# A change to a kernel

A Trainium2 kernel in raw Bass. Each change is traced through the code before it is run; then its result is given, and at the end why.

## The inputs

From the reference program:

~~~python
D_MODEL = 1024
BATCH = 1
SEQ = 256
DEPTH = 2
GRID_W = 64
CTX_LEN = 256
N_MIXERS = 4
HEAD_DIM = 64
ATTN_SCALE = HEAD_DIM ** -0.5
ROPE_THETA = 10000.0
NORM_EPS = 1e-6
Q_BLOCK = 128
N_MOD = 6
DA_HEADS = D_MODEL // (2 * HEAD_DIM)
NA_HEADS = D_MODEL // HEAD_DIM
NA_ROWS_MAX = 8
NA_COLS = 16
LRU_WIDTH = D_MODEL
LRU_BLOCK = 256
LRU_BLOCKS = LRU_WIDTH // LRU_BLOCK
LRU_CONV = 4
LRU_C = 8.0
GQA_Q_HEADS = D_MODEL // HEAD_DIM
GQA_KV_HEADS = GQA_Q_HEADS // 4
D_FF = 4 * D_MODEL
N_FOX = 6
N_DSA = 5
N_SB = 5
N_IDX_HEADS = 8
IDX_DIM = 64
TOPK_MAX = 256
N_MEM = 256
N_CA_HEADS = 4
CA_HEAD_DIM = 128
D_FF_2 = 2816
N_BRANCH = 3
HALF_STEP = 0.5
FGATE_BIAS_OFFSET = 3.0
FOX_W = N_FOX * HEAD_DIM
DSA_W = N_DSA * HEAD_DIM
SB_W = N_SB * HEAD_DIM
CA_W = N_CA_HEADS * CA_HEAD_DIM
IN_SPLITS = (3 * FOX_W, N_FOX, 3 * DSA_W, N_IDX_HEADS * IDX_DIM, IDX_DIM, N_IDX_HEADS, 3 * SB_W, N_BRANCH * D_MODEL)
_drawn_inputs = setup_inputs
def setup_inputs(seed=0):
    out = dict(first_inputs(seed))
    for name, value in second_inputs(seed + 1).items():
        if name != "x":
            out[name + "_2"] = value
    return out
def setup_inputs(seed=0):
    import zlib
    import numpy as np
    out = dict(_drawn_inputs(seed))
    spreads = {}
    factors = {'norm1_g': 6.374,
     'norm2_g': 3.005,
     'a_q_norm_g': 8.0,
     'a_k_norm_g': 8.0,
     'a_lambda_q1': 4.54,
     'a_lambda_k1': 5.833,
     'a_lambda_q2': 4.504,
     'a_lambda_k2': 5.464,
     'a_subln_g': 5.749,
     'b_q_norm_g': 8.0,
     'b_k_norm_g': 8.0,
     'b_rpb': 8.0,
     'ffn1_norm_2': 4.157,
     'mix_norm_2': 2.883,
     'b_fgate_2': 49.704,
     'ca_norm_2': 8.0,
     'mem_norm_2': 8.0,
     'ffn2_norm_2': 5.457,
     'final_norm_2': 7.895}
    for name, (base, spread) in spreads.items():
        noise = np.random.default_rng([zlib.crc32(name.encode()), seed]).standard_normal(out[name].shape)
        drawn = base * np.exp(spread * noise) if base else spread * noise
        out[name] = jnp.asarray(drawn.astype(out[name].dtype))
    for name, factor in factors.items():
        out[name] = (out[name] * factor).astype(out[name].dtype)
    return out
~~~

## The kernel

This version passes the check below. Parts that the changes do not touch are left out, as marked.

~~~python
import math
from contextlib import ExitStack
import numpy as np
import concourse.bass as bass
from concourse import mybir
F32 = mybir.dt.float32
F32R = mybir.dt.float32r
I32 = mybir.dt.int32
ALU = mybir.AluOpType
ACT = mybir.ActivationFunctionType
P = 128
D = 1024
KT = D // P
S = 256
CTX = slice(0, S)
LAT = slice(S, 2 * S)
ALL = slice(0, 2 * S)
# ... lines 18 to 58 left out
def _rows():
    n = 0
    for name, count in (("norm1", 16), ("norm2", 16), ("bmod", 96), ("ffn1", 16), ("mix", 16),
# ... lines 62 to 68 left out
def constant_pack():
    parts = []
    def put(name, a):
        full = np.zeros((P, a.shape[1]), np.float32)
        full[: a.shape[0]] = a
        CONST[name] = (sum(x.shape[1] for x in parts), a.shape[1])
# ... lines 75 to 89 left out
    put("cos", np.cos(ang.astype(np.float32)).T[pair])
    put("sin", np.sin(ang.astype(np.float32)).T[pair])
# ... lines 92 to 124 left out
        assert key not in self.where, key
# ... lines 126 to 133 left out
    def nth(self, key):
        return self.where[key] + 1
# ... lines 136 to 146 left out
def units(kind):
    if kind == "diff":
        return [(h, t, 512 if t >= 2 else 256) for h in range(DA_HEADS) for t in (2, 3, 0, 1)]
    if kind == "mem":
        return [(h, t, 256) for h in range(CA_HEADS) for t in range(2)]
    return [(h, t, P * (t + 1)) for h in range(N_FOX + N_DSA) for t in range(2)]
MASK_FROM = 3
NEAR_STEPS = [(pair, t) for pair in range(NA_HEADS // 2) for t in range(2)]
def head_norm(i, lag):
    h, rest = divmod(i - lag, 4)
    return h if rest == 0 and 0 <= h < DA_HEADS else None
def stick_step(i, lag):
    h, rest = divmod(i - lag, 2)
    return h if rest == 0 and 0 <= h < N_SB else None
# ... lines 161 to 166 stand in the diff
    if i < STICK_FROM:
        return i
    j = STICK_FROM + (i - STICK_FROM) // 2
    return j if (i - STICK_FROM) % 2 == 0 and j < LATE_GATES else None
def search_part(i):
    if i < 4:
        return 0, i, 4
    return (1, i - 4, 8) if i < STICK_FROM else None
def modulation_step(i):
    places = (0, 1, 3, 5, 6)
    n = QK_MOD + i // 8 * 5 + (places.index(i % 8) if i % 8 in places else -99)
    return n if QK_MOD <= n < LATER_MOD else None
MOD_GROUPS = ((0, FIRST_MOD), (FIRST_MOD, 16), (FIRST_MOD + 16, 16), (FIRST_MOD + 32, 8))
# ... lines 180 to 182 left out
def modulation_group(n):
    return next((g, n - first) for g, (first, count) in enumerate(MOD_GROUPS) if first <= n < first + count)
HEAD_NORM_STEPS = 4 * DA_HEADS + 9
NORMS = ([("n1", 0), ("n2", 0), ("n1", 1), ("n2", 1), ("nm",)]
         + [key for l in range(DEPTH) for key in ((("f", l, 1), "n"), ("mix", l), ("ca", l), (("f", l, 2), "n"))] + [("fin",)])
POOLED = [(("f", l, which), "n") for l in range(DEPTH) for which in (1, 2)] + [("fin",)]
OUT_SPLITS = (4 * DA_HEADS + 2, 4 * DA_HEADS + 6)
def program(nc, I, out):
    ctx = ExitStack()
    with ctx:
# ... lines 193 to 195 left out
        def over(name, shape, at, dt=F32):
            where[name] = at
            return nc.alloc_sbuf_tensor_at(name, shape, dt, offset=at)
        def place(name, shape, dt=F32):
            t = over(name, shape, here[0], dt)
            here[0] += (4 * int(np.prod(shape[1:])) + 31) // 32 * 32
# ... lines 202 to 220 left out
        con = place("con", [P, PACK.shape[1]])
# ... lines 222 to 253 left out
        def C(name):
            a, n = CONST[name]
            return con[:, a:a + n]
# ... lines 257 to 280 left out
        def own_rows(h):
            return slice(h % 2 * HEAD, h % 2 * HEAD + HEAD)
# ... lines 283 to 289 left out
        def backward(x):
            return bass.AP(tensor=x.tensor, offset=x.offset + P - 1, ap=[list(x.ap[0]), [P, x.shape[1] // P], [-1, P]])
# ... lines 292 to 311 left out
        a_full, a_free = sem("a_full"), sem("a_free")
        v_full, v_free = sem("v_full"), sem("v_free")
        A, V = Pool(pa, a_full, a_free), Pool(pv, v_full, v_free)
# ... lines 315 to 379 left out
        WHOLE = slice(0, P)
        def block_of(tiles, width, *parts, split=True):
            blocks.append((split, tiles, width, parts))
        def columns(w, c0, n, split=True):
            tiles = w.shape[0] // P
# ... lines 385 to 423 left out
        def head_out(w, heads, last=slice(0, HEAD)):
# ... lines 425 to 430 left out
        def second_weights(l):
# ... lines 432 to 455 left out
            head_out(I["w_sb_out_2"][l], N_SB, slice(HEAD, P))
# ... lines 457 to 492 left out
        def wide_queries(key, j):
            return (2 * j, 2 * j + 1) if key[0][0] == "dsa" and j < N_DSA // 2 else ()
# ... lines 495 to 500 left out
        def stick_place(h):
            if h == N_SB - 1:
                return slice(HEAD, P), O_AT["dsa"] + N_DSA // 2
            return slice(h % 2 * HEAD, h % 2 * HEAD + HEAD), O_AT["sb"] + h // 2
# ... lines 505 to 509 left out
        def put_rows(name, src):
            r, n = ROWS[name], src.shape[0]
# ... lines 512 to 516 left out
        for name, key in (("norm1", "norm1_g"), ("norm2", "norm2_g"), ("bmod", "b_mod"), ("ffn1", "ffn1_norm_2"),
                          ("mix", "mix_norm_2"), ("ca", "ca_norm_2"), ("mem", "mem_norm_2"), ("ffn2", "ffn2_norm_2"),
# ... lines 519 to 521 left out
        for name, key in (("aq", "a_q_norm_g"), ("ak", "a_k_norm_g"), ("bq", "b_q_norm_g"), ("bk", "b_k_norm_g")):
# ... lines 523 to 531 left out
        def _(pe):
            seen = Seen()
            state = {"block": 0, "raw": 0, "split": 0, "used": 0}
            def mm(o, lhsT, rhs, start, stop, full=None):
                m = nc.tensor.matmul(o, lhsT=lhsT, rhs=rhs, start=start, stop=stop)
                if full is not None:
                    m.then_inc(full, 1)
            def turn(o, x, full=None):
                m = nc.tensor.transpose(o, x, C("ident"))
                if full is not None:
# ... lines 542 to 556 left out
            def used(pool, key, block=None):
                done[state["block"] if block is None else block] = (pool.full, pool.nth(key))
            def passes(o, a, b, first, last):
                for j, (x, y) in enumerate(((a[0], b[1]), (a[1], b[0]), (a[0], b[0]))):
                    m = nc.tensor.matmul(o, lhsT=x, rhs=y, start=first and j == 0, stop=last and j == 2)
# ... lines 562 to 571 left out
            def group(pool, key, o, pairs):
# ... lines 573 to 575 left out
                for i, (a, b, ready) in enumerate(pairs):
                    if ready is not None:
# ... lines 578 to 584 left out
            def quarters(at, rows=lambda k: slice(0, P)):
                return lambda k: (quarter(HTh, at(k))[rows(k), :], quarter(HTl, at(k))[rows(k), :])
            def linear(pool, key, n0, offsets, x, N, ready=False, rows=lambda k: slice(0, P), tile_ready=lo_ready,
                       between=lambda k: None, wide=(P, P, P, P)):
                wh, wl = split_slot()
                tiles = wh.shape[1]
# ... lines 591 to 622 left out
            LAT_TOKS = [slice(S + t * P, S + (t + 1) * P) for t in range(2)]
            X_TOKS = [(X_AT, t) for t in range(2)]
            CTX_TOKS = [slice(t * P, (t + 1) * P) for t in range(2)]
            def norm(key, tcols):
                N = tcols.stop - tcols.start
                if key in POOLED:
                    group(A, key, lambda b: b[:, 0:N],
                          [(C("ones")[:, 0:P], squares(0)[:, 0:N],
                            lambda: pe.wait_ge(sum_ready, seen.more(sum_ready, KT - 2))),
                           (C("ones")[:, 0:P], squares(KT - 1)[:, 0:N],
                            lambda: pe.wait_ge(sq_ready, seen.more(sq_ready, KT)))])
                    return
                group(A, key, lambda b: b[:, 0:N],
                      [(C("ones")[:, 0:P], squares(k)[:, 0:N], lambda: pe.wait_ge(sq_ready, seen.more(sq_ready)))
# ... lines 637 to 644 left out
            def turn_rows(key, rows):
                if V.taken():
                    pe.wait_ge(v_free, V.taken())
                n = rows.shape[0]
                m = nc.tensor.transpose(V.take(key)[:, 0:n], rows, C("ident")[0:n, 0:n])
# ... lines 650 to 662 left out
            def fold_group(g):
                pe.wait_ge(mod_copied, g + 1)
                if A.taken():
                    pe.wait_ge(a_free, A.taken())
# ... lines 667 to 689 left out
            def attention(tag, kind, todo, scores, values, dv, o_rows, also=lambda i: None, behind=lambda i: None):
                for i in range(len(todo) + 3):
                    if i < len(todo):
                        for m in range(2 if kind == "diff" else 1):
                            pairs = scores(*todo[i], m)
                            if V.taken():
                                pe.wait_ge(v_free, V.taken())
                            b = V.take((tag, "S", i, m))
                            for j, (q, k, *where) in enumerate(pairs):
                                last = j == len(pairs) - 1
                                mm(b[:, where[0] if where else slice(0, todo[i][2])], q, k, j == 0, last,
                                   v_full if last else None)
                    if i:
                        behind(i - 1)
                    if 0 <= i - 2 < len(todo):
                        u = i - 2
                        n = todo[u][2] // P
                        pe.wait_ge(pn_ready, seen.more(pn_ready))
                        if A.taken():
                            pe.wait_ge(a_free, A.taken())
                        b = A.take((tag, "T", u))
                        src = Pb[:, u % 3 * 2, :]
                        for t in range(n):
                            turn(b[:, t * P:(t + 1) * P], src[:, t * P:(t + 1) * P], a_full if t == n - 1 else None)
                    if i >= 3:
                        u = i - 3
                        h, qt, nk = todo[u]
                        pe.wait_ge(a_free, A.nth((tag, "T", u)))
                        r = o_rows(h)
                        group(V, (tag, "O", u), lambda b: b[r, 0:P],
                              [(values(h, t), PT[:, u % 2, t * P:(t + 1) * P], None) for t in range(nk // P)])
                    also(i)
                behind(len(todo) + 2)
            def sub(h):
                return slice(h % 2 * HEAD, h % 2 * HEAD + HEAD)
            def plain_scores(q, k):
                return lambda h, t, n, m: [(q[sub(h), h // 2, t * P:(t + 1) * P], k[sub(h), h // 2, 0:n])]
            def near_attention(tag):
                for s in range(len(NEAR_STEPS) + 3):
# ... lines 729 to 735 left out
                    if 0 <= s - 2 < len(NEAR_STEPS):
                        for m in range(2):
                            ready = pn_ready if m else dv_ready
                            pe.wait_ge(ready, seen.more(ready))
                            if A.taken():
                                pe.wait_ge(a_free, A.taken())
# ... lines 742 to 745 left out
                    if s >= 3:
                        pair, t = NEAR_STEPS[s - 3]
                        pe.wait_ge(a_free, A.nth((tag, "T", s - 3, 1)))
# ... lines 749 to 757 left out
            def first_layer(i):
# ... lines 759 to 764 left out
                for j in range(order + 2):
# ... lines 766 to 781 left out
                    if 0 <= j - 1 < order:
                        c = tiles[j - 1][1]
                        n = c.stop - c.start
                        pe.wait_ge(a_free, A.nth(("qk", i, j - 1)))
                        group(A, ("qs", i, j - 1), lambda b: b[:, 0:n], [(C("block"), SQ[:, (j - 1) % 2, 0:n], None)])
                    if j >= order:
                        tokens_major(A, ("v", i, j - order), split_slot(), CTX_TOKS + LAT_TOKS)
                    if j >= 2 and i == 0:
                        pe.wait_ge(qn_ready, seen.more(qn_ready))
                        group(V, ("qr", i, j - 2), lambda b: b[:, 0:S], [(C("pairs"), tiles[j - 2][0][:, LAT], None)])
# ... lines 792 to 799 left out
                if i == 0:
                    pe.wait_ge(q_ready, seen.more(q_ready, order))
                    todo = units("diff")
                    pe.wait_ge(a_free, A.nth((("v", i, 3), 3)))
                    def head_sums(step_):
                        h = head_norm(step_, 8)
                        if h is not None:
                            pe.wait_ge(o_sq, seen.more(o_sq))
                            group(A, ("os", i, h), lambda b: b[:, 0:512], [(C("ones")[:, 0:P], SQ[:, h % 2, :], None)])
                        n = modulation_step(step_)
                        if n is not None:
# ... lines 811 to 813 left out
                    attention(("att", i), "diff", todo,
                              lambda h, t, n, m: [(Qa[m * HEAD:(m + 1) * HEAD, h, t * P:(t + 1) * P],
                                                   Ka[m * HEAD:(m + 1) * HEAD, h, 0:n])],
                              lambda h, t: Va[:, t, h * P:(h + 1) * P], P, lambda h: slice(0, P), behind=head_sums)
# ... lines 818 to 823 left out
                else:
                    pe.wait_ge(qn_ready, seen.more(qn_ready, order))
                    pe.wait_ge(a_free, A.nth((("v", i, 3), 3)))
                    near_attention(("att", i))
                    pe.wait_ge(v_free, V.nth((("att", i), "O", len(NEAR_STEPS) - 1)))
# ... lines 829 to 895 left out
            def rotate(tag, j, x):
                pe.wait_ge(a_free, A.nth((tag, j)))
                n = x.shape[0]
                group(V, (tag, j, "r"), lambda b: b[0:n, 0:S], [(C("halves")[0:n, 0:n], x, None)])
            def mixer(l):
                pe.wait_ge(const_late, 16)
                norm(("mix", l), LAT)
# ... lines 903 to 913 left out
                pe.wait_ge(a_free, A.nth(((("dsa", l), "qk"), 2)))
                if V.taken():
                    pe.wait_ge(v_free, V.taken())
                b = V.take(("iw", l))
                for t in range(2):
                    m = nc.tensor.transpose(b[:, t * N_IDX:(t + 1) * N_IDX], DQ[HEAD:LAST_Q, 2, t * P:(t + 1) * P],
                                            C("ident")[HEAD:LAST_Q, HEAD:LAST_Q])
                m.then_inc(v_full, 1)
                turns = rotations(l)
                def index(n):
                    for t, h in index_steps(n):
# ... lines 925 to 930 stand in the diff
                        pe.wait_ge(f_ready, seen.more(f_ready))
                        if V.taken():
                            pe.wait_ge(v_free, V.taken())
                        b = V.take(("cum", l))
# ... lines 935 to 941 stand in the diff
                for n in range(2):
                    tokens_major(A, ("sv", l, n), split_slot(), X_TOKS)
                    index(1 + n)
                pe.wait_ge(q_ready, seen.more(q_ready, len(turns) - 5))
                pe.wait_ge(ch_ready, seen.more(ch_ready))
                gate_weights = []
                def gate(j):
                    if j % 2 == 0:
                        gate_weights[:] = split_slot()
                    wh, wl = gate_weights
# ... lines 952 to 967 left out
                def mix_rows(h):
                    return slice(0, HEAD) if h == N_FOX + N_DSA - 1 else slice(0, P)
                def branch(br, columns_):
                    at, heads = ((O_AT["fox"], N_FOX), (O_AT["dsa"], N_DSA), (O_AT["sb"], N_SB))[br]
                    if br == 2:
                        rows = lambda k: slice(0, P) if k < 2 else stick_place(N_SB - 1)[0]
                        tile = lambda k: at + k if k < 2 else stick_place(N_SB - 1)[1]
                    else:
                        rows = lambda k: slice(0, P if 2 * k + 2 <= heads else HEAD)
# ... lines 977 to 979 left out
                def stick(step_):
                    h = stick_step(step_, 0)
                    if h is not None:
                        if V.taken():
                            pe.wait_ge(v_free, V.taken())
                        b = V.take(("z", l, h))
                        for t in range(2):
                            mm(b[:, t * S:(t + 1) * S], SK[sub(h), h // 2, t * P:(t + 1) * P], SQb[sub(h), h // 2, :],
                               True, True, v_full if t else None)
                    h = stick_step(step_, 4)
                    if h is not None:
                        pe.wait_ge(z_one, seen.more(z_one))
                        l1 = Z[:, h % 3, :]
                        if V.taken():
                            pe.wait_ge(v_free, V.taken())
                        b = V.take(("za", l, h))
                        mm(b[:, 0:S], C("later"), l1[:, 0:S], True, False)
                        mm(b[:, 0:S], C("ones")[:, 0:P], l1[:, S:2 * S], False, True)
                        mm(b[:, S:2 * S], C("later"), l1[:, S:2 * S], True, True, v_full)
                    h = stick_step(step_, 7)
                    if h is not None:
                        pe.wait_ge(z_att, seen.more(z_att))
                        r, c = slice(0, P), slice(h // 2 * P, h // 2 * P + P)
                        if h == N_SB - 1:
                            r, c = stick_place(h)[0], slice(h * HEAD, h * HEAD + HEAD)
                        group(V, ("zo", l, h), lambda b: b[r, 0:S],
                              [(SV[:, t, c], TMP[:, h % 2, t * S:(t + 1) * S], None) for t in range(2)])
                def behind(i):
                    if i < 2:
                        index(3 + i)
                    if gate_tile(i) is not None:
                        gate(gate_tile(i))
                pe.wait_ge(pads_ready, 1 if l == 0 else 2)
                attention(("mix", l, "att"), "mix", units("mix"), mix_scores, mix_values, HEAD,
                          mix_rows, lambda i: stick(i - STICK_FROM), behind)
                for i in range(len(units("mix")) + 3, MIX_STEPS):
                    stick(i - STICK_FROM)
# ... lines 1017 to 1025 left out
            def cross(l):
# ... lines 1027 to 1031 left out
                pe.wait_ge(a_free, A.nth((("cq", l), 1)))
                def scores(h, t, n, m):
                    if (h, t) == (2, 0):
                        pe.wait_ge(a_free, A.nth((("cq", l), 3)))
                    return [(CQ[:, h, t * P:(t + 1) * P], CK[:, h, 0:n])]
                def beside(i):
                    if i < 2:
                        tokens_major(A, ("cv", l, i), split_slot(), [(MEM_AT, t) for t in range(2)])
                    if i == 2:
                        linear(A, ("cq", l), 2, (0, P), hx, S)
                def values(h, t):
                    if t == 0:
                        pe.wait_ge(a_free, A.nth((("cv", l, h // 2), 1)))
                    return CV[:, t, h * P:(h + 1) * P]
                attention(("mem", l), "mem", units("mem"), scores, values, P, lambda h: slice(0, P), behind=beside)
                pe.wait_ge(v_free, V.nth((("mem", l), "O", len(units("mem")) - 1)))
# ... lines 1048 to 1061 left out
            for t in range(2):
                for half in range(2):
                    if A.taken():
                        pe.wait_ge(a_free, A.taken())
# ... lines 1066 to 1070 left out
        def _(act):
# ... lines 1072 to 1079 left out
            def prepare(parts=(0, 1)):
                p = prepared[0]
                if p == len(splits):
                    return
                prepared[0] += parts[-1]
                i = splits[p]
                if parts[0] == 0:
                    act.wait_ge(w_ready[i % RING], loaded(i))
                    if p >= SPLIT:
                        full, value = done[splits[p - SPLIT]]
                        act.wait_ge(full, value)
                for half in parts:
                    for rows, a, b in halves_of(i)[half]:
                        ins = nc.scalar.activation(Wh[rows, p % SPLIT, a:b], ring[rows, i % RING, a:b], ACT.Copy)
                    ins.then_inc(w_hi, 1)
# ... lines 1095 to 1114 left out
            def inverse_root(root, mean, sums, count):
                nc.scalar.activation(root, sums, ACT.Ln, bias=C("eps"), scale=1.0 / count).then_inc(log_ready, 1)
                nc.scalar.activation(mean, sums, ACT.Identity, bias=C("eps"), scale=1.0 / count)
                act.wait_ge(log_ready, seen.more(log_ready))
                nc.scalar.activation(root, root, ACT.Exp, scale=-0.5).then_inc(a_free, 1)
# ... lines 1120 to 1126 left out
            def norm(key, tcols, root, shift=None, mean=XQ[:, 0, :], split=False, layer=0, rest=False):
# ... lines 1128 to 1133 left out
                if shift is not None:
# ... lines 1135 to 1140 left out
            def copy(key, dst, src, scale=1.0, func=ACT.Copy):
                act.wait_ge(a_full, A.nth(key))
                b = A.bank(key)
                nc.scalar.activation(dst, src(b), func, scale=scale).then_inc(a_free, 1)
            def copy_group(g):
                first, count = MOD_GROUPS[g]
                act.wait_ge(mod_used, first + count)
# ... lines 1148 to 1150 left out
            def copy_folded(g):
# ... lines 1152 to 1156 left out
                nc.scalar.activation(modt[:, g % 2, 0:2 * n], b[:, 0:2 * n], ACT.Copy).then_inc(a_free, 1)
            def attention(tag, kind, todo, also=lambda i: None, after=lambda i: None):
                maps = 2 if kind == "diff" else 1
                for i in range(len(todo) + 2):
                    if i < len(todo):
                        n = todo[i][2]
                        for m in range(maps):
                            act.wait_ge(v_free, V.nth((tag, "S", i, m)))
                            nc.scalar.activation(Pb[:, i % 3 * 2 + m, 0:n], Lb[:, i % 2 * 2 + m, 0:n], ACT.Exp,
                                                 bias=nm[:, i % 2, m:m + 1], scale=-1.0,
                                                 accum_out=rs[:, i % 3, m:m + 1]).then_inc(p_ready, 1)
                    also(i)
                    if i >= 2:
                        u = i - 2
                        n = todo[u][2]
                        copy((tag, "T", u), PT[:, u % 2, 0:n], lambda b: b[:, 0:n])
                    after(i)
# ... lines 1174 to 1184 left out
            def first_layer(i):
# ... lines 1186 to 1200 left out
                for j in range(len(tiles) + 1):
# ... lines 1202 to 1204 left out
                    for t in ((0, 1) if j == 0 else (j,) if 1 < j < len(tiles) else ()):
# ... lines 1206 to 1211 left out
                        nc.scalar.activation(SQ[:, t % 2, 0:n], made, ACT.Square).then_inc(a_free, 1)
# ... lines 1213 to 1232 left out
                if i == 0:
                    todo = units("diff")
                    def head_norms(step_):
                        h = head_norm(step_, 7)
                        if h is not None:
                            act.wait_ge(v_free, V.nth((("att", i), "O", 4 * h + 3)))
                            nc.scalar.activation(SQ[:, h % 2, :], Oa[:, h, :], ACT.Square).then_inc(o_sq, 1)
                        h = head_norm(step_, 9)
                        if h is not None:
# ... lines 1242 to 1251 left out
                        if h is not None:
                            rounded(HTh[:, h, :], TMP[:, h % 2, :])
                    attention(("att", i), "diff", todo, head_norms)
# ... lines 1255 to 1257 left out
                else:
                    near_attention(("att", i))
# ... lines 1260 to 1293 left out
            def ffn(l, which):
# ... lines 1295 to 1305 left out
                if l == 0 and which == 1:
                    act.wait_ge(ang_ok, seen.more(ang_ok))
                    nc.scalar.activation(C("sin"), C("sin"), ACT.Sin).then_inc(rope_ok, 1)
                    nc.scalar.activation(C("cos"), C("cos"), ACT.Sin).then_inc(rope_ok, 1)
# ... lines 1310 to 1324 left out
            def index(l, n):
                for t, h in index_steps(n):
                    nk = P * (t + 1)
                    i = h + t * N_IDX
                    act.wait_ge(a_full, A.nth(("ix", l, t, h)))
                    b = A.bank(("ix", l, t, h))
                    if i >= 2:
                        act.wait_ge(ix_used, l * 2 * N_IDX + i - 1)
                    nc.scalar.activation(TMP[:, i % 2, 0:nk], b[:, 0:nk], ACT.Relu).then_inc(a_free, 1)
# ... lines 1334 to 1338 left out
            def section_values(key, dst, cut_, after=lambda n: None):
                n = dst.shape[2] - 256
# ... lines 1341 to 1343 left out
                after(0)
                for t in range(2):
# ... lines 1346 to 1350 left out
                    nc.scalar.activation(dst[:, t, 256:], b[:, cut_:cut_ + n], ACT.Copy).then_inc(a_free, 1)
                prepare()
                after(1)
            def section(tag, q, k):
                pairs_of((tag, "qk"), [x[:, t, :] for x, t in pair_tiles(q, k)], lambda j: SCALE if j < 3 else 1.0)
            def dsa_section(tag):
                for j, (x, t) in enumerate(pair_tiles(DQ, DK)):
                    if j == 2:
# ... lines 1359 to 1361 left out
                        nc.scalar.activation(x[HEAD:LAST_Q, t, :], b[HEAD:LAST_Q, 0:S], ACT.Copy).then_inc(a_free, 1)
# ... lines 1363 to 1366 left out
            def mixer(l):
                norm(("mix", l), LAT, RS, split=True, rest=True)
                for j in range(N_FOX):
# ... lines 1370 to 1374 left out
                    ins.then_inc(a_free, 1)
# ... lines 1376 to 1382 left out
                nc.scalar.activation(fg[:, :, :], fg[:, :, :], ACT.Ln, bias=C("ones")[:, 0:1]).then_inc(fe_ready, 1)
# ... lines 1384 to 1388 left out
                index(l, 0)
                section_values(("sv", l), SV, 256 - HEAD, lambda n: index(l, 1 + n))
                def stick(step_):
                    h = stick_step(step_, 1)
                    if h is not None:
                        act.wait_ge(v_free, V.nth(("z", l, h)))
                        e = ZL[:, h % 4, :]
                        step(nc.scalar.activation(e, Z[:, h % 3, :], ACT.Abs))
                        step(nc.scalar.activation(e, e, ACT.Exp, scale=-1.0))
                        nc.scalar.activation(e, e, ACT.Ln, bias=C("ones")[:, 0:1]).then_inc(z_log, 1)
                    h = stick_step(step_, 5)
# ... lines 1400 to 1419 stand in the diff
                    copy((("g", l), j), G[:, j, :], lambda b: b[:, 0:S], 1.0, ACT.Sigmoid)
                    if j % 2:
                        prepare()
                    if j == LATE_GATES + 1:
                        opened(KT, 2 * KT)
                opened(2 * KT, LATE_GATES)
                for _ in range(4):
                    prepare()
                for n in range(KT):
                    act.wait_ge(t_ready, seen.more(t_ready))
                    nc.scalar.activation(quarter(HTh, M_AT[n]), TMP[:, n % 2, 0:S], ACT.Copy).then_inc(m_hi, 1)
# ... lines 1431 to 1436 left out
            def cross(l):
# ... lines 1438 to 1447 left out
                def beside(i):
                    if 1 <= i < 3:
                        for t in range(2):
                            copy((("cv", l, i - 1), t), CV[:, t, (i - 1) * 256:i * 256], lambda b: b[:, 0:256])
                        prepare()
                    if i == 3:
                        queries((2, 3))
                queries((0, 1))
                attention(("mem", l), "mem", units("mem"), beside)
# ... lines 1457 to 1479 left out
        def _(dve):
# ... lines 1481 to 1489 left out
            def copy_in(key, dst, src, lo=None):
# ... lines 1491 to 1493 left out
                if lo is not None:
# ... lines 1495 to 1498 left out
            def prepare(parts=(0, 1)):
                p = prepared[0]
                if p == len(splits):
                    return
                prepared[0] += parts[-1]
                i = splits[p]
                for half in parts:
                    dve.wait_ge(w_hi, 2 * p + half + 1)
                    for rows, a, b in halves_of(i)[half]:
                        ins = v.tensor_tensor(Wl[rows, p % SPLIT, a:b], ring[rows, i % RING, a:b],
                                              Wh[rows, p % SPLIT, a:b].bitcast(F32), ALU.subtract)
                    ins.then_inc(w_split, 1)
# ... lines 1511 to 1533 left out
            def add_group(g):
                first, count = MOD_GROUPS[g]
                layer, block = divmod(first, MOD_BLOCKS)
                bias_ = ROWS["bmod"] + layer * N_MOD * KT
                dve.wait_ge(a_free, A.nth(("modt", g)))
                for j in range(2):
                    for w in range(2):
                        at, end = 2 * block + j, 2 * (block + count)
                        ins = v.tensor_tensor(MOD[:, layer, at:end:2, w],
                                              modt[:, g % 2, 2 * count * j + w:2 * count * (j + 1):2],
                                              cols[:, bias_ + at:bias_ + end:2], ALU.add)
# ... lines 1545 to 1567 left out
            def root(key, r, N, mean=XQ[:, 0, :]):
                dve.wait_ge(a_free, A.nth(key))
# ... lines 1570 to 1618 left out
            def zeros(n):
                z = C("zero")
                return bass.AP(tensor=z.tensor, offset=z.offset, ap=[list(z.ap[0]), [0, n]])
            def attention(tag, kind, todo, mask, scale, o_dst, also=lambda i: None):
                maps = 2 if kind == "diff" else 1
                for i in range(len(todo) + 3):
                    if i < len(todo):
                        n = todo[i][2]
                        for m in range(maps):
                            key = (tag, "S", i, m)
                            dve.wait_ge(v_full, V.nth(key))
                            b = V.bank(key)
                            v.tensor_tensor_reduce(Lb[:, i % 2 * 2 + m, 0:n], b[:, 0:n], mask(*todo[i]), -scale, -NEG,
                                                   ALU.add, ALU.min, nm[:, i % 2, m:m + 1]).then_inc(v_free, 1)
                    if 0 <= i - 1 < len(todo):
                        u = i - 1
                        n = todo[u][2]
                        dve.wait_ge(p_ready, seen.more(p_ready, maps))
                        step(v.reciprocal(rr[:, u % 3, 0:maps], rs[:, u % 3, 0:maps]))
                        p0 = Pb[:, u % 3 * 2, 0:n]
                        if maps == 1:
                            v.tensor_scalar(p0, p0, rr[:, u % 3, 0:1], None, ALU.mult).then_inc(pn_ready, 1)
                        else:
                            step(v.tensor_tensor(rr[:, u % 3, 1:2], rr[:, u % 3, 1:2], lamt[:, 5:6], ALU.mult))
                            step(v.tensor_scalar(p0, p0, rr[:, u % 3, 0:1], None, ALU.mult))
                            v.scalar_tensor_tensor(p0, Pb[:, u % 3 * 2 + 1, 0:n], rr[:, u % 3, 1:2], p0,
                                                   ALU.mult, ALU.add).then_inc(pn_ready, 1)
                    if i >= 3:
                        h, t, _ = todo[i - 3]
                        r, *dst = o_dst(h, t)
                        copy_in((tag, "O", i - 3), dst[0], lambda b: b[r, 0:P], *dst[1:])
                    also(i)
            def sub(h):
                return slice(h % 2 * HEAD, h % 2 * HEAD + HEAD)
            def near_attention(tag):
                for s in range(len(NEAR_STEPS) + 3):
                    if s < len(NEAR_STEPS):
# ... lines 1656 to 1658 left out
                        for m in range(2):
                            h = 2 * pair + m
                            key = (tag, "S", s, m)
                            at, first = s % 2 * 2 + m, mx[:, s % 2, m:m + 1]
                            dve.wait_ge(v_full, V.nth(key))
                            b = V.bank(key)
                            step(v.tensor_tensor_reduce(Lb[:, at, CTX], b[:, CTX], zeros(S), -1.0, -NEG,
                                                        ALU.add, ALU.min, first))
                            v.tensor_tensor_reduce(Lb[:, at, LAT], b[:, LAT], bias[h // 4][:, t, h % 4, :], -1.0, first,
# ... lines 1668 to 1679 left out
            def two_heads(at):
                def place_of(h, t):
                    r, q = sub(h), slice(t * P, (t + 1) * P)
                    return r, quarter(HTh, at + h // 2)[r, q], quarter(HTl, at + h // 2)[r, q]
                return place_of
            def rotated(x, m, key, cos, sin, wide=()):
                step(v.tensor_tensor(T1[0:m, :], x, cos[0:m, :], ALU.mult))
                dve.wait_ge(v_full, V.nth(key))
                b = V.bank(key)
                v.tensor_tensor(T2[0:m, :], b[0:m, 0:S], sin[0:m, :], ALU.mult).then_inc(v_free, 1)
                dve.wait_ge(v_free, V.nth(key))
                for h in wide:
                    ins = v.tensor_tensor(DQw[own_rows(h), h, :], T1[own_rows(h), :], T2[own_rows(h), :], ALU.add)
                if not wide:
                    ins = v.tensor_tensor(x, T1[0:m, :], T2[0:m, :], ALU.add)
                ins.then_inc(q_ready, 1)
                dve.wait_ge(q_ready, seen.more(q_ready))
            def first_layer(i):
# ... lines 1698 to 1707 left out
                else:
                    dve.wait_ge(a_free, A.nth(("n1", i)))
# ... lines 1710 to 1713 left out
                for j in range(len(tiles) + 1):
                    if j < len(tiles):
# ... lines 1716 to 1720 left out
                        dve.wait_ge(a_free, A.nth(("qs", i, j)))
# ... lines 1722 to 1725 left out
                    if i == 0 and j >= 1:
                        rotated(tiles[j - 1][0][:, LAT], P, ("qr", i, j - 1), C("cos"), C("sin"))
                for _ in range(4 if i else 2):
                    prepare()
                if i == 0:
                    todo = units("diff")
                    mixing_factor()
                    def head_norms(step_):
# ... lines 1734 to 1738 left out
                        if h is not None:
                            r = RQ[:, h % 2, :]
                            dve.wait_ge(a_free, A.nth(("os", i, h)))
# ... lines 1742 to 1745 left out
                        if h is not None:
# ... lines 1747 to 1749 left out
                    attention(("att", i), "diff", todo, lambda h, t, n: zeros(n), 1.0,
                              lambda h, t: (slice(0, P), Oa[:, h, t * P:(t + 1) * P]), head_norms)
# ... lines 1752 to 1755 left out
                else:
                    near_attention(("att", i))
# ... lines 1758 to 1761 left out
                for c in range(FF1 // P // CHUNK + 1):
# ... lines 1763 to 1766 left out
                    if c < FF1 // P // CHUNK:
                        for j in range(CHUNK):
                            key = (("up", i), c * CHUNK + j)
                            t = TMP[:, j % 2, 0:N]
                            dve.wait_ge(a_free, A.nth(key))
# ... lines 1772 to 1828 left out
            def search(t, part, parts):
                n = P * (t + 1)
                w = work[:, 0:n]
                causal = C("ncausal")[:, t * S:t * S + n]
# ... lines 1833 to 1858 left out
            def mixer(l):
                norm(("mix", l), "mix", l * KT)
# ... lines 1861 to 1864 left out
                for t in range(2):
                    dve.wait_ge(a_free, A.nth((("fv", l, 1), t)))
# ... lines 1867 to 1881 left out
                def index(n):
                    for t, h in index_steps(n):
                        i = h + t * N_IDX
                        dve.wait_ge(a_free, A.nth(("ix", l, t, h)))
                        x = TMP[:, i % 2, 0:P * (t + 1)]
                        s = score[:, t, 0:P * (t + 1)]
                        if h == 0:
                            ins = v.tensor_scalar(s, x, wix[:, t, h:h + 1], None, ALU.mult)
                        else:
                            ins = v.scalar_tensor_tensor(s, x, wix[:, t, h:h + 1], s, ALU.mult, ALU.add)
                        ins.then_inc(ix_used, 1)
                        dve.wait_ge(ix_used, seen.more(ix_used))
# ... lines 1894 to 1907 stand in the diff
                            ins = v.tensor_scalar(FK[r, h, :], cum[r, :], C("ident")[r, c:c + 1], None, ALU.mult)
                        ins.then_inc(ch_ready, 1)
                        dve.wait_ge(ch_ready, seen.more(ch_ready))
                index(0)
                for n in range(2):
                    prepare()
                    index(1 + n)
                def stick(step_):
                    h = stick_step(step_, 0)
                    if h is not None:
                        copy_in(("z", l, h), Z[:, h % 3, :], lambda b: b[:, 0:512])
                    h = stick_step(step_, 3)
                    if h is not None:
                        z, lb = Z[:, h % 3, :], ZL[:, h % 4, :]
                        dve.wait_ge(z_log, seen.more(z_log))
                        step(v.scalar_tensor_tensor(lb, z, 0.0, lb, ALU.min, ALU.subtract))
                        v.tensor_tensor(z, lb, z, ALU.subtract).then_inc(z_dif, 1)
                    h = stick_step(step_, 4)
                    if h is not None:
                        dve.wait_ge(v_full, V.nth(("za", l, h)))
                        b = V.bank(("za", l, h))
                        v.tensor_tensor(ZL[:, h % 4, :], b[:, 0:512], ZL[:, h % 4, :], ALU.add).then_inc(v_free, 1)
                    h = stick_step(step_, 7)
                    if h is not None:
                        r, j = stick_place(h)
# ... lines 1933 to 1944 stand in the diff
                    return C("ncausal")[:, t * S:t * S + n] if h < N_FOX else nkeep[:, t, 0:n]
# ... lines 1946 to 1952 stand in the diff
                dve.wait_ge(a_free, A.nth((("g", l), GATE_TILES - 1)))
                for br in range(3):
                    merge(l, br)
                dve.wait_ge(m_ready, (l + 1) * KT)
                for n in range(4):
                    residual(lambda k: (("mo", l), k), 1.0, (2 * n, 2 * n + 1), 2)
                    normed_quarters(CTX, lambda k: col("mem", l * KT + k), RM[:, :], MEM_AT, memory_tiles(n))
            def cross(l):
                prepare()
                norm(("ca", l), "ca", l * KT)
                prepare()
                attention(("mem", l), "mem", units("mem"), lambda h, t, n: zeros(n), CA_SCALE,
                          lambda h, t: (slice(0, P),) + tuple(quarter(x, O_AT["mem"] + h)[:, t * P:(t + 1) * P]
# ... lines 1966 to 1970 left out
            def angles():
# ... lines 1972 to 1975 left out
                step(v.tensor_scalar(T2, T1, C("freq"), None, ALU.mult))
# ... lines 1977 to 1986 left out
                cos, sin = C("cos"), C("sin")
                step(v.tensor_scalar(cos, T2, pi / 2, None, ALU.add))
                step(v.tensor_scalar(T1, cos, pi, -2 * pi, ALU.is_gt, ALU.mult))
                step(v.tensor_tensor(cos, cos, T1, ALU.add))
                step(v.tensor_scalar(cos, cos, lim, -lim, ALU.min, ALU.max))
                v.tensor_scalar(sin, T2, lim, -lim, ALU.min, ALU.max).then_inc(ang_ok, 1)
# ... lines 1993 to 2005 left out
        def _(pool):
            def mask_columns(c, n):
                x = bias[c][:, n // 4, n % 4, :]
                nc.gpsimd.tensor_tensor(x, x, C("ncol"), ALU.add).then_inc(bias_ok, 1)
# ... lines 2010 to 2014 left out
            def context_norm():
# ... lines 2016 to 2018 left out
                pool.wait_ge(a_free, A.nth(("n1", 1)))
# ... lines 2020 to 2036 left out
            def sum_squares(key):
                at, a = NORMS.index(key) * KT, squares(0)[:, 0:S]
# ... lines 2039 to 2070 left out
            pool.wait_ge(v_free, V.nth((("att", 1), "O", len(NEAR_STEPS) - 1)))
            pool.dma_start(posi[:, :], spread(I["positions_2"], [[1, S]])).then_inc(pos_in, 16)
            pool.dma_start(memtok[:, :, :], I["mem_2"][0].rearrange("(t p) d -> p t d", p=P)).then_inc(mem_in, 16)
            for l in range(DEPTH):
# ... lines 2075 to 2082 left out
                for step_ in range(STICK_STEPS):
                    h = stick_step(step_, 3)
                    if h is not None:
                        z = Z[:, h % 3, :]
                        pool.wait_ge(z_dif, l * N_SB + h + 1)
                        nc.gpsimd.tensor_tensor(z, z, C("before"), ALU.mult).then_inc(z_one, 1)
                    h = stick_step(step_, 6)
                    if h is not None:
                        w = TMP[:, h % 2, :]
                        pool.wait_ge(z_exp, l * N_SB + h + 1)
                        nc.gpsimd.tensor_tensor(w, w, C("before"), ALU.mult).then_inc(z_att, 1)
# ... lines 2094 to 2100 left out
        def _(sp):
# ... lines 2102 to 2104 left out
            for i, (_, tiles, width, parts) in enumerate(blocks):
                if i >= RING:
                    if blocks[i - RING][0]:
                        sp.wait_ge(w_split, 2 * (splits.index(i - RING) + 1))
# ... lines 2109 to 2121 left out
            sp.wait_ge(a_free, A.nth(("out", 1, 1)))
# ... lines 2123 to 2130 left out
def kernel(**inputs):
# ... lines 2132 to 2137 left out
    for name in _INS + ["pack"]:
        a = PACK if name == "pack" else _np.ascontiguousarray(inputs[name])
        arrays[f"in_{name}_dram"] = a
        args[name] = nc.dram_tensor(f"in_{name}_dram", a.shape, _mybir.dt.from_np(a.dtype), kind="ExternalInput").ap()
# ... lines 2142 to 2145 left out
~~~

## The check

Each version is built for the chip and then run in the instruction-level simulator with its race detector on. The run must end, and the outputs must be finite and agree with the reference within bounds. A version can fail by a data race, a semaphore race, a deadlock, NaN or inf, wrong values, a read of memory that it has not written, or a refusal by the build. The simulator fills memory that was never written with NaN and refuses most reads of bytes that still belong to an earlier tile.

## Change 1, to the kernel above

~~~diff
--- before.py
+++ after.py
@@ -161,6 +161,7 @@
 STICK_STEPS = 2 * (N_SB - 1) + 8
 STICK_FROM = 2 * N_FOX
 MIX_STEPS = STICK_FROM + STICK_STEPS
+TURNS = ((0, 3), (3, 6), (6, 9), (9, 11))
 GATE_TILES = 3 * D // P
 LATE_GATES = GATE_TILES - 4
 def gate_tile(i):
@@ -925,6 +926,8 @@
                         nk = P * (t + 1)
                         group(A, ("ix", l, t, h), lambda b: b[:, 0:nk],
                               [(IQ[sub(h), h // 2, t * P:(t + 1) * P], IK[sub(h), 0, 0:nk], None)])
+                for key, n, x in turns[slice(*TURNS[0])]:
+                    rotate(key, n, x)
                 for j, offsets in enumerate(((0, P), (0, HEAD), (0, P))):
                     linear(A, (("sb", l), "qk"), 2 * j, offsets, hx, S)
                     if j == 0:
@@ -935,7 +938,7 @@
                         mm(b[:, 0:P], fgw[:, 0, :], C("upto"), True, True)
                         mm(b[:, P:S], fgw[:, 0, :], C("ones")[:, 0:P], True, False)
                         mm(b[:, P:S], fgw[:, 1, :], C("upto"), False, True, v_full)
-                    for key, n, x in turns[4 * j:4 * j + 4]:
+                    for key, n, x in turns[slice(*TURNS[j + 1])]:
                         rotate(key, n, x)
                 pe.wait_ge(q_ready, seen.more(q_ready, 5))
                 index(0)
@@ -1400,20 +1403,23 @@
                     if h is not None:
                         act.wait_ge(v_free, V.nth(("za", l, h)))
                         nc.scalar.activation(TMP[:, h % 2, :], ZL[:, h % 4, :], ACT.Exp).then_inc(z_exp, 1)
-                def beside(i):
-                    if i < 2:
-                        index(l, 3 + i)
-                    stick(i - STICK_FROM)
-                    j = gate_tile(i)
+                def gate_of(i):
+                    if 1 <= i < 3:
+                        index(l, 2 + i)
+                    j = gate_tile(i - 1) if i else None
                     if j is not None:
                         copy((("g", l), j), G[:, j, :], lambda b: b[:, 0:S])
-                        if j % 2:
-                            prepare()
+                def beside(i):
+                    stick(i - STICK_FROM)
+                    j = gate_tile(i - 1) if i else None
+                    if j is not None and j % 2:
+                        prepare()
                 def opened(a, b):
                     act.wait_ge(a_free, A.nth((("g", l), b - 1)))
                     nc.scalar.activation(G[:, a:b, :], G[:, a:b, :], ACT.Sigmoid).then_inc(g_ready, 1)
-                attention(("mix", l, "att"), "mix", units("mix"), after=beside)
-                for i in range(len(units("mix")) + 2, MIX_STEPS):
+                attention(("mix", l, "att"), "mix", units("mix"), gate_of, beside)
+                for i in range(len(units("mix")) + 2, MIX_STEPS + 1):
+                    gate_of(i)
                     beside(i)
                 opened(0, KT)
                 for j in range(LATE_GATES, GATE_TILES):
@@ -1894,14 +1900,17 @@
                 if l == 0:
                     dve.wait_ge(rope_ok, seen.more(rope_ok, 2))
                 turns = rotations(l)
+                def turned(first, end):
+                    for key, n, x in turns[first:end]:
+                        dve.wait_ge(a_free, A.nth((key, n)))
+                        rotated(x, x.shape[0], (key, n, "r"), C("cos"), C("sin"), wide_queries(key, n))
+                turned(*TURNS[0])
                 for j in range(3):
                     prepare()
                     if j == 0:
                         copy_in(("cum", l), cum, lambda b: b[:, 0:S])
                         dve.wait_ge(v_free, V.nth(("cum", l)))
-                    for key, n, x in turns[4 * j:4 * j + 4]:
-                        dve.wait_ge(a_free, A.nth((key, n)))
-                        rotated(x, x.shape[0], (key, n, "r"), C("cos"), C("sin"), wide_queries(key, n))
+                    turned(*TURNS[j + 1])
                     if j == 0:
                         for h in range(N_FOX):
                             r, c = other_rows(h), h if h % 2 else HEAD + h
@@ -1933,12 +1942,12 @@
                         hi, lo = [quarter(x, j)[r, :] for x in (HTh, HTl)]
                         copy_in(("zo", l, h), hi, lambda b: b[r, 0:S], lo)
                 def beside(i):
-                    if i < 2:
-                        index(3 + i)
+                    if 1 <= i < 3:
+                        index(2 + i)
                     if search_part(i) is not None:
                         search(*search_part(i))
                     stick(i - STICK_FROM)
-                    j = gate_tile(i - 1) if i else None
+                    j = gate_tile(i - 2) if i >= 2 else None
                     if j is not None and j % 2:
                         prepare()
                 def mix_mask(h, t, n):
@@ -1946,7 +1955,7 @@
                 def mix_place(h, t):
                     return two_heads(O_AT["fox"])(h, t) if h < N_FOX else two_heads(O_AT["dsa"])(h - N_FOX, t)
                 attention(("mix", l, "att"), "mix", units("mix"), mix_mask, 1.0, mix_place, beside)
-                for i in range(len(units("mix")) + 3, MIX_STEPS):
+                for i in range(len(units("mix")) + 3, MIX_STEPS + 1):
                     beside(i)
                 for _ in range((GATE_TILES - LATE_GATES) // 2):
                     prepare()
~~~

### Trace

1. Hunks in order.
 - `TURNS = ((0, 3), (3, 6), (6, 9), (9, 11))` is new.
 - PE mixer: turns 0 to 2 are issued before the "sb" linears, and the three loop trips take 3, 3 and 2 more. This touches V banks, `v_full`, `v_free`.
 - ACT mixer: index and gate copies move to `gate_of(i)`, run as `also` and shifted one trip. `beside` keeps `stick` and `prepare`, and the tail runs to `MIX_STEPS + 1`. This touches A banks, G, TMP, `a_free`, `w_hi`.
 - DVE mixer: `turned(*TURNS[0])` comes before the loop and the rest inside it.
 - DVE `beside`: index one trip later, prepare one trip later, tail one trip longer.

2. Does `TURNS` cover every rotation? `rotations(l)` is not printed. The old slices were 0:4, 4:8, 8:12, so at most 12 are used. DSA queries and keys have five heads, hence 3 + 3 tiles. The index queries have 8*64 = 512 columns, 4 tiles, and the index key has 1. That makes 11. It fits the waits `q_ready` by 5 and then by `len(turns) - 5`, which is 6. The new ranges end at 11 without gap or repeat.

3. Does the V order agree? PE now takes iw, r0, r1, r2, cum, r3 to r5, r6 to r8, r9 and r10. DVE runs `turned(0,3)`, prepare, `copy_in(("cum", l)...)`, `turned(3,6)`, then the rest, so the order is the same. The copy of iw stands in omitted lines before `turns = rotations(l)`, or somewhere in that stretch. PE issues iw ahead of all turns in both versions, so the printed order does not conflict with it.

4. Can the early rotates block? `rotate` waits for `A.nth((tag, j))`. Only the definition of `index` stands between `turns = rotations(l)` and the new loop, and none of the 11 keys is an "sb" key, so the producing linears were issued earlier on PE. ACT frees them without help from a later PE instruction. DVE then waits `v_full` for r0, which PE issues before it needs the "sb" slot. `prepare` on DVE follows r2, and PE waits for nothing of that prepare before r2. `f_ready` is awaited by PE after r2. Its producer is in omitted lines, and nothing printed moves it after `turned`.

5. Are the rotated bytes safe? `rotated` waits `v_full` before the product with `sin`, then `v_free`, writes x or DQw, and waits `q_ready` before T1 and T2 are reused. PE has finished its read of x by then, because the semaphore rides on the matmul. Index reads come after PE's wait for 5 on `q_ready`, and turns 0 to 5 are done by DVE's trip j = 0. FK is written from `cum` after its copy, as the wait `V.nth(("cum", l))` requires.

6. ACT order over A. At PE trip i the takes are: `behind(i - 1)`, meaning index(2+i) for i = 1, 2 and gate `gate_tile(i-1)`, then T(i-2). ACT trip i now runs exp(i), index(2+i), gate `gate_tile(i-1)`, T(i-2).
 - i = 1: index(3), gate 0.
 - i = 2: index(4), gate 1, T0.
 - i = 13: gate_tile(12) = 12, T11.
 - i = 23: gate_tile(22) = 17, T21.

 The `a_free` sequence therefore equals the take sequence.

7. The tail. There are 22 units. `STICK_STEPS` is 16, `MIX_STEPS` is 28, `LATE_GATES` is 20. ACT attention ends at i = 23, and the tail covers 24 to 28. Gate 18 belongs to step 24, copied at i = 25. Gate 19 belongs to step 26, copied at i = 27. At 28, gate_tile(27) is None. `stick(16)` finds no head for lags 1 and 5, since 15 is odd and 11 is odd. DVE runs 25 to 28; at 28, gate_tile(26) = 19 gives its last prepare. `stick(16)` on DVE: lag 0 gives 8, lag 4 gives 6, both out of range, and lags 3 and 7 are odd. Both sides prepare once for each odd gate up to 19, so the counts match.

8. Can a gate wait in the tail lock the stick chain? PE issues gate 18 in `behind(24)`, after stick(12). Stick(12) needs z_one for h = 4, which rests on ACT step 9 and DVE step 11, both earlier. ACT's step 13 exp of h = 4 follows gate 18 and waits for that za result. PE's stick(15) needs z_att from that exp, at ACT trip 25, and gate 19 is copied at trip 27. Where PE issues gate 19 is left out, but either place leaves ACT with nothing to supply to it after trip 25.

9. Does the later prepare starve PE? DVE at i = 3 first waits for O(0). PE issues O(0) after `behind(2)`, which calls `split_slot()` for gate 2. The prepare for gate 1 now comes after that wait, in DVE `beside(3)`. If it were the one that fills gate 2's slot, there would be a cycle. ACT's prepare for p waits `done[splits[p - SPLIT]]`, and each consumption is followed by one prepare: "sv" copies, then `prepare()`. With the lead at SPLIT, the prepare after gate 1 refills the slot of gates 0 and 1, and gates 2 and 3 already have theirs whenever SPLIT is at least 2. SPLIT is not printed; its use as a rotating index `p % SPLIT` suggests more than one. Gates 4 and 5 are needed at PE trip 5, two trips after the prepare at DVE 3. ACT supplies `w_hi` at its trip 2, after T0, so no cycle follows.

10. Index against search. DVE ran index(3) before `search(0, 0, 4)` at i = 0; now that search comes first. Does it need a t = 0 score from index(3)? `index_steps` is left out. Sixteen steps over five calls average 3.2, so three even calls reach at least 9, beyond the 8 of t = 0. t = 1 is searched from i = 4, and index(4) runs at i = 2. An uneven split could break this, but no printed line shows one.

11. Index waits between engines. ACT at trip 1 runs exp(0), exp(1), then index(3) with `ix_used` waits. DVE at trip 1 gives S(1), normalises unit 0 and enters index(3). Each step's `a_free` and `ix_used` alternate over two TMP slots. PE's T(0) needs `pn_ready`, given before DVE's index at trip 1. Trip 2 repeats this with index(4).

12. Attention buffers. Moving copies before T does not move T past exp(i+1), so Pb's three slots and PT's two keep their order. G is written later than before and read after `opened`, behind `a_free`. No operand has a new shape or memory.

13. Weighing: orders, counts and tails agree. The riskiest access is the first search's read of `score` before index(3), followed by the prepare that now stands behind O(0). The second is closed by `done[splits[p - SPLIT]]` with two or more slots; the first rests on the even split. The forecast is a pass.

Verdict before the run: it passes the check (chance of passing: 84 in 100).

### Result

The version passed the check. It also gave the right result on a Trainium2 chip.

## Why change 1 passed

A near version deadlocked:

~~~text
DeadlockException: Deadlock detected!
simulate(): machine quiescent with 55 timeline(s) still parked — deadlock:
  core 0 I-21894: parked on SemWait { wait: SyncWait { sync_type: semaphore, id: 103, ant_name: Some("v_free"), wait_mode: sem_ge_imm, wait_value: Some(390), wait_reg: None }, receive_overhead_ns: 8 }
  core 0 I-27153: parked on SemWait { wait: SyncWait { sync_type: semaphore, id: 101, ant_name: Some("a_free"), wait_mode: sem_ge_imm, wait_value: Some(291), wait_reg: None }, receive_overhead_ns: 7 }
[cut]
~~~

From that version to this one:

~~~diff
--- before.py
+++ after.py
@@ -1943,6 +1943,6 @@
                         copy_in(("zo", l, h), hi, lambda b: b[r, 0:S], lo)
                 def beside(i):
-                    if i < 2:
-                        index(3 + i)
+                    if 1 <= i < 3:
+                        index(2 + i)
                     if search_part(i) is not None:
                         search(*search_part(i))
~~~

The tightest place is the start of the "mix" attention, where ACT's index(3) moved from behind exp(0) to behind exp(1). ACT's trip 1 first waits `act.wait_ge(v_free, V.nth((tag, "S", i, m)))` for S(1), then `also(i)` runs `gate_of(1)` and with it `index(l, 3)`. S(1) is freed by DVE's `tensor_tensor_reduce(...).then_inc(v_free, 1)` at the top of DVE trip 1. So DVE must not wait for index(3) before that.

`if 1 <= i < 3:` with `index(2 + i)` ensures this: DVE `beside(1)` runs index(3) after S(1), and `beside(2)` runs index(4) after S(2). ACT trips 1 and 2 match them.

The near version kept `if i < 2:` with `index(3 + i)` on DVE. In trip 0 DVE then waits `dve.wait_ge(a_free, A.nth(("ix", l, t, h)))` for a copy that ACT makes only after exp(1), while exp(1) waits for S(1), which DVE frees in trip 1. The message shows one timeline parked on `v_free` (390) and one on `a_free` (291). These are likely ACT and DVE; the message prints no engine or key. The rule comes from the code: each engine runs its own in-order stream, so two streams must not each wait for a later instruction of the other.

The trace in hindsight. Step 11 decided it: it places DVE's index(3) after S(1) at trip 1. It never quotes ACT's `v_free` wait for S(1), and step 13 ranks the search and prepare above it, so the real risk was closed only in part.

Step 11 is false in "ACT at trip 1 runs exp(0), exp(1)": trip 1 runs exp(1) only; exp(0) belongs to trip 0. Step 9's "Gates 4 and 5 are needed at PE trip 5" holds for the weight slot they share, which gate 4 takes there; `behind(i - 1)` issues gate 5 itself at trip 6.

Steps 9 and 10 rested on unseen `SPLIT` and `index_steps`, step 2 on unseen `rotations(l)`. The passing run settles that none of these breaks the check. Step 8's open place of gate 19 on PE is likewise settled.

To carry over. When work is moved past a wait on one engine's loop, check in the first trips that the partner engine consumes it only after the increment that this wait needs, and shift both loops together.
